# A change to a kernel

A Trainium2 kernel in raw Bass. Each change is traced through the code before it is run; then its result is given, and at the end why.

## The inputs

From the reference program:

~~~python
D_MODEL = 1024
BATCH = 1
SEQ = 256
DEPTH = 2
A_HEADS = 8
A_HEAD_DIM = 64
A_ROT_DIM = A_HEAD_DIM // 4
A_WIDTH = A_HEADS * A_HEAD_DIM
MOBA_BLOCK = 256
MOBA_TOPK = 3
MOBA_Q_CHUNK = 16
B_HEADS = 8
B_NOPE_DIM = 64
B_ROPE_DIM = 32
B_QK_DIM = B_NOPE_DIM + B_ROPE_DIM
B_V_DIM = 64
B_WIDTH = B_HEADS * B_V_DIM
B_Q_RANK = 384
B_KV_RANK = 256
ATTN_Q_BLOCK = 128
ROPE_THETA = 500000.0
N_BRANCH = 2
EPS = 1e-6
NEG = -1e30
D_FF = 2816
N_EXPERTS = 8
EXPERT_TOPK = 2
N_DENSE = (DEPTH + 1) // 2
N_MOE = DEPTH // 2
IN_SPLITS = (A_WIDTH, A_WIDTH, A_WIDTH, B_Q_RANK, B_KV_RANK, B_ROPE_DIM, N_BRANCH * D_MODEL)
IN_WIDTH = sum(IN_SPLITS)
SPLIT_IDX = tuple(int(v) for v in np.cumsum(IN_SPLITS)[:-1])
kernel_name = "hybrid_moba_mla_gated_moe_block"
_drawn_inputs = setup_inputs
def setup_inputs(seed: int = 0) -> dict:
    key = jax.random.key(seed)
    ks = jax.random.split(key, 24)
    f32 = jnp.float32
    def w(k, shape, fan_in):
        return jax.random.normal(k, shape, f32) * (fan_in ** -0.5)
    def g(k, shape):
        return 1.0 + 0.1 * jax.random.normal(k, shape, f32)
    return {
        "x": jax.random.normal(ks[0], (BATCH, SEQ, D_MODEL), f32),
        "attn_norm": g(ks[1], (DEPTH, D_MODEL)),
        "w_in": w(ks[2], (DEPTH, D_MODEL, IN_WIDTH), D_MODEL),
        "moba_q_norm": g(ks[3], (DEPTH, A_HEAD_DIM)),
        "moba_k_norm": g(ks[4], (DEPTH, A_HEAD_DIM)),
        "mla_cq_norm": g(ks[5], (DEPTH, B_Q_RANK)),
        "w_uq": w(ks[6], (DEPTH, B_Q_RANK, B_HEADS * B_QK_DIM), B_Q_RANK),
        "mla_ckv_norm": g(ks[7], (DEPTH, B_KV_RANK)),
        "w_ukv": w(ks[8], (DEPTH, B_KV_RANK, B_HEADS * (B_NOPE_DIM + B_V_DIM)), B_KV_RANK),
        "mla_q_norm": g(ks[9], (DEPTH, B_QK_DIM)),
        "mla_k_norm": g(ks[10], (DEPTH, B_QK_DIM)),
        "w_branch_a": w(ks[11], (DEPTH, A_WIDTH, D_MODEL), A_WIDTH),
        "w_branch_b": w(ks[12], (DEPTH, B_WIDTH, D_MODEL), B_WIDTH),
        "w_out": w(ks[13], (DEPTH, D_MODEL, D_MODEL), D_MODEL),
        "ffn_norm": g(ks[14], (DEPTH, D_MODEL)),
        "dense_w_gate_up": w(ks[15], (N_DENSE, D_MODEL, 2 * D_FF), D_MODEL),
        "dense_w_down": w(ks[16], (N_DENSE, D_FF, D_MODEL), D_FF),
        "router_w": w(ks[17], (N_MOE, D_MODEL, N_EXPERTS), D_MODEL),
        "expert_w_gate_up": w(ks[18], (N_MOE, N_EXPERTS, D_MODEL, 2 * D_FF), D_MODEL),
        "expert_w_down": w(ks[19], (N_MOE, N_EXPERTS, D_FF, D_MODEL), D_FF),
    }
def setup_inputs(seed=0):
    import zlib
    import numpy as np
    out = dict(_drawn_inputs(seed))
    spreads = {}
    factors = {}
    for name, (base, spread) in spreads.items():
        noise = np.random.default_rng([zlib.crc32(name.encode()), seed]).standard_normal(out[name].shape)
        drawn = base * np.exp(spread * noise) if base else spread * noise
        out[name] = __import__('jax').numpy.asarray(drawn.astype(out[name].dtype))
    for name, factor in factors.items():
        out[name] = (out[name] * factor).astype(out[name].dtype)
    return out
~~~

## The kernel

This version passes the check below. Parts that the changes do not touch are left out, as marked.

~~~python
import math
from contextlib import ExitStack
import numpy as np
import concourse.bass as bass
from concourse import mybir
F32 = mybir.dt.float32
F32R = mybir.dt.float32r
I32 = mybir.dt.int32
BF16 = mybir.dt.bfloat16
ALU = mybir.AluOpType
ACT = mybir.ActivationFunctionType
AX_X = mybir.AxisListType.X
P = 128
D = 1024
T = 256
NT = T // P
DT = D // P
# ... lines 18 to 28 left out
OFF_Q, OFF_K, OFF_V, OFF_LOW = 0, WIDTH, 2 * WIDTH, 3 * WIDTH
OFF_GATE = OFF_LOW + LOW
DFF = 2816
# ... lines 32 to 38 stand in the diff
FF = len(FF_W)
BLOCKS = tuple(w // P for w in FF_W)
BESIDE = ((0, 2), (2, 4), (4, DT))
# ... lines 42 to 45 left out
ON_ACT = tuple(range(16))
B_TURNS = range(4, 12)
B_PIECES = {k: slice((0, 4, 6)[k - 2], (4, 6, 8)[k - 2]) if k < 5 else slice(0) for k in range(2, 16)}
# ... lines 49 to 54 stand in the diff
KT_D = PIECE // STRIP
QUARTER = D // STRIPS
E_UNIT = STRIPS * 2 * PIECE
E_BLOCKS = E_UNIT // QUARTER
DN_UNITS = KT_D * STRIPS // E_BLOCKS
PER_ITEM = PIECES * (KT_E + DN_UNITS)
SLOTS = 12
assert KT_D * STRIP == PIECE and E_BLOCKS * DN_UNITS == KT_D * STRIPS
def gu_no(i, c, b):
    return KT_E * c + b if i == 0 else PER_ITEM * i + 12 * c + b - DN_UNITS
def dn_no(i, c, u):
    if c:
        return PER_ITEM * (i + 1) + u + (KT_E - DN_UNITS if i < NEXP - 1 else -DN_UNITS)
    return PER_ITEM * i + 2 * KT_E + u
def packed_experts(gate_up, down):
    e = gate_up.shape[0]
    g = gate_up.reshape(e, STRIPS, KT_E, STRIP, 2, STRIPS, PIECES, PIECE).transpose(0, 6, 2, 1, 3, 5, 4, 7)
# ... lines 72 to 77 stand in the diff
        return (n, n + 1) if n % 2 == 0 else ()
    return (n,) if n < 2 * HEADS else ()
MERGES = ((0, 0), (1, 0), (0, 1), (1, 1))
# ... lines 81 to 104 left out
def late_no(i, at, more=0):
# ... lines 106 to 135 left out
        both = lambda a, b: np.concatenate([a, b], 1).reshape(NT, P, rot).transpose(1, 0, 2).reshape(P, NT * rot)
# ... lines 137 to 145 left out
        self.bank, self.fill, self.free, self.done = bank, fill, free, done
# ... lines 147 to 149 left out
    def use(self, bank, evacs=1, fills=1):
# ... lines 151 to 157 left out
def trunk(nc, a, out, h_rows):
# ... lines 159 to 215 left out
    tile["route"] = banks.use(0)
    tile["rank"] = banks.use(2)
# ... lines 218 to 229 left out
    with ExitStack() as ctx:
        def sb(name, shape, dt=F32):
            return ctx.enter_context(nc.sbuf_tensor(name, shape, dt))
        def sem(name):
            return ctx.enter_context(nc.semaphore(name))
# ... lines 235 to 237 left out
        def over(name, shape, at, dt=F32R):
            return nc.alloc_sbuf_tensor_at(name, shape, dt, offset=at)
        ps = [ctx.enter_context(nc.psum_tensor(f"ps{b}", [P, 512], F32)) for b in range(8)]
# ... lines 241 to 253 left out
        MIX_COLS = 20224
        mix_at, mix = placed("mix", [P, MIX_COLS])
# ... lines 256 to 267 left out
        def con(name):
            return cst[:, CONST[name][0]:CONST[name][1]]
# ... lines 270 to 279 left out
        def part(n):
            top[0] += n
            return top[0] - n
# ... lines 283 to 320 left out
        o = part(CAP)
        meta_T = mix[:, o:o + CAP]
        o = part(6 * (ITEMS + 2))
        route = mix[:, o:o + 6 * (ITEMS + 2)].rearrange("p (q i) -> p q i", q=6)
        o = part(6)
        stage = mix[:, o:o + 6]
        o = part(3 * GROUPS)
# ... lines 328 to 344 stand in the diff
        units = [in_mix[3], in_mix[2], in_split[0], in_split[1], in_mix[1], in_mix[0]] + in_split[2:]
        xT = over("xT", [P, DT, T], hT_at, F32)
        e_act = over("e_act", [P, GROUPS, PIECE], hT_at, F32)
        eT = over("eT", [P, GROUPS, D // STRIPS], hT_at + 4 * DT * T, F32)
        hidT = [over("hidT_0", [P, GROUPS, PIECE], hT_at + 4 * (DT * T + GROUPS * D // STRIPS), F32),
                over("hidT_1", [P, GROUPS, PIECE], mix_at + 4 * hidT_1_at, F32)]
        x_rows, y_rows = (h[:, t, 0:GROUPS * QUARTER].rearrange("p (g c) -> p g c", g=GROUPS) for t in range(NT))
# ... lines 352 to 360 left out
        drained = [sem(f"bank{b}_drained") for b in range(8)]
# ... lines 362 to 402 left out
        unit_in = [sem(f"unit{r}_in") for r in range(SLOTS)]
        e_used = sem("e_used")
        gu_done = sem("gu_done")
        e_silu = sem("e_silu")
        hid_done = sem("hid_done")
        hidT_set = sem("hidT_set")
        y_done = sem("y_done")
# ... lines 410 to 412 left out
        eT_set = sem("eT_set")
# ... lines 414 to 423 left out
        rows_in = sem("rows_in")
        y_out = sem("y_out")
        rows_added = sem("rows_added")
        rows_landed = sem("rows_landed")
        route_exp = sem("route_exp")
# ... lines 429 to 434 stand in the diff
        staged = sem("staged")
        dve_step = sem("dve_step")
# ... lines 437 to 458 left out
        def _(sp):
# ... lines 460 to 490 left out
            def load_x(t):
                sp.dma_start(x[:, t, :], a["x"][0, t * P:(t + 1) * P, :]).then_inc(x_in[t], 16)
            def load_constants():
                sp.dma_start(cst[:, P:], a["consts"][:, P:]).then_inc(const_in, 16)
                at = 0
                for w, n in (("moba_q_norm", A_DIM), ("moba_k_norm", A_DIM), ("mla_q_norm", B_DIM), ("mla_k_norm", B_DIM)):
                    sp.dma_start(g_heads[:, :, at:at + n], a[w].partition_broadcast(P)).then_inc(heads_in, 16)
                    at += n
                sp.dma_start(ffn_col[:, :], a["ffn_cols"]).then_inc(ffn_col_in, 16)
                sp.dma_start(router[:, :, :], a["router_w"][0].rearrange("(k p) e -> p k e", p=P)).then_inc(router_in, 16)
            sp.dma_start(cst[:, 0:P], a["consts"][:, 0:P]).then_inc(ident_in, 16)
            load_x(0)
            for u, (kind, x0, x1, _) in enumerate(UNITS):
# ... lines 504 to 508 left out
                if u >= RAW:
                    sp.wait_ge(split, u - RAW + 1)
                if kind == "gu" and x0 == FF - 1:
                    for g in range(2):
                        sp.dma_start(one_of_two(raw[r], x1, g), beside(a["dense_w_gate_up"][0], x1, g)).then_inc(raw_in[r], 16)
                else:
                    k, c, src = source(kind, x0, x1)
                    sp.dma_start(raw[r][:, 0:k * c].rearrange("p (k c) -> p k c", k=k), rows(src)).then_inc(raw_in[r], 16)
            def filled_(*key):
                t_ = tile[key]
                sp.wait_ge(filled[t_.bank], t_.fill)
            def first_free(n):
# ... lines 521 to 526 left out
                elif n in (2, 3):
                    sp.wait_ge(split, NU + n - 3)
                elif n == 4:
                    t_ = tile["mT", DEPTH - 1, 1, 1]
                    sp.wait_ge(drained[t_.bank], t_.done)
                    sp.dma_start(g_row, a["ffn_norm"][DEPTH - 1].partition_broadcast(P)).then_inc(g_row_in, 16)
                elif n == 6:
                    sp.wait_ge(used, used_count[U["wo", DEPTH - 1, 1]])
                elif n == 9:
                    filled_("wo", DEPTH - 1, 1, 1)
            def load(n, e, place):
                if n < SLOTS:
                    first_free(n)
# ... lines 540 to 558 stand in the diff
                    sp.dma_start(units[at % SLOTS][:, :], a["experts"][e, at]).then_inc(unit_in[at % SLOTS], 16)
            sp.wait_ge(items_known, 1)
            last = sp.value_load(last_item[0:1, 0:1], min_val=NEXP - 1, max_val=ITEMS - 1)
            with sp.If(last > NEXP - 1):
                for k in range(1, PASSES):
                    load_late(k * NEXP, 0)
                    with sp.Fori(1, NEXP) as e:
                        load_late(e + k * NEXP, e)
        @block.tensor
        def _(pe):
            def fill(t):
                pe.wait_ge(drained[t.bank], t.free)
# ... lines 571 to 573 left out
            def evacuated(t):
                pe.wait_ge(drained[t.bank], t.done)
# ... lines 576 to 587 left out
            def own(parts, k, t):
# ... lines 589 to 923 left out
            def routing():
                r_ = tile["route"]
# ... lines 926 to 939 left out
                t_ = tile["rank"]
                start(t_)
                chosen, before, every = chosen_b, con("earlier").bitcast(BF16), con("ones").bitcast(BF16)
                bank = ps[t_.bank]
                n_ = tile["total"]
# ... lines 945 to 954 left out
                pe.matmul(bank[:, 8:16], before, chosen[:, 1, :], start=False, stop=True, skip_group_check=True).then_inc(filled[t_.bank], 1)
# ... lines 956 to 959 left out
                last.then_inc(filled[n_.bank], 1)
                for _ in range(10):
                    pe.matmul(ps[1][:, 0:2 * P], before, both, start=True, stop=True)
            def strip(q):
                return slice(STRIP * q, STRIP * (q + 1))
# ... lines 965 to 989 left out
            def gather_first():
                for b in range(4, 8):
                    pe.wait_ge(drained[b], bank_done[b])
                pe.wait_ge(first_sel, 1)
                for b in range(KT_E):
                    for t in range(NT):
                        for q in range(STRIPS):
                            at = QUARTER * q + STRIP * b
                            last = pe.matmul(ps[4 + b // 2][strip(q), (b % 2) * CAP:(b % 2 + 1) * CAP], x[:, t, at:at + STRIP],
# ... lines 999 to 1001 left out
            def gate_up_e(i, c):
                first = isinstance(i, int) and i + c == 0
                for b in range(KT_E):
# ... lines 1005 to 1031 stand in the diff
                unit = down_unit(i, c, u, arriving and blk == 0)
                at = (g % 2) * QUARTER
# ... lines 1034 to 1062 stand in the diff
                pe.matmul(ps[6][:, :], warm[:, 0:P], warm, start=True, stop=True)
            pe.wait_ge(ident_in, 16)
            pe.wait_ge(first_gain_in, 16)
# ... lines 1066 to 1078 left out
            for b in range(4):
                pe.wait_ge(drained[b], bank_done[b])
            for i in range(NEXP):
                gate_up_e(i, 0)
                if i:
                    down_e(i - 1, 1)
                else:
# ... lines 1086 to 1097 stand in the diff
                    for c in range(PIECES):
                        down_e(i, c)
        @block.scalar
        def _(act):
# ... lines 1102 to 1109 left out
            def copy_out(dst, t_, src):
                act.copy(dst, src).then_inc(drained[t_.bank], 1)
            def scaled_out(dst, t_, src, t):
                act.mul(dst, src, rs_x[:, t:t + 1]).then_inc(drained[t_.bank], 1)
# ... lines 1114 to 1118 left out
            def square(n, t):
                if n == 0:
                    act.wait_ge(x_in[t], 16)
                for half in range(2) if n else ():
                    t_ = tile["dense", t, half] if n == 2 else tile["wo", n // 2, t, half]
                    act.wait_ge(drained[t_.bank], t_.done)
# ... lines 1125 to 1143 left out
            def mixer(l):
# ... lines 1145 to 1163 left out
                for j, rs in enumerate(((0, 1), (2,), (3, 4))):
                    t_ = tile["lowT", l, j]
                    full(t_)
                    for n, r in enumerate(rs):
                        g = gain(l, "cq", r) if r < 3 else gain(l, "ckv", r - 3)
                        act.mul(lowT[0][:, r, :], ps[t_.bank][:, n * T:(n + 1) * T], g).then_inc(lowT_hi_set, 1)
# ... lines 1170 to 1265 left out
                for c in range(4):
                    for t in range(NT):
                        t_ = tile["gate", l, c, t]
                        act.wait_ge(drained[t_.bank], t_.done)
# ... lines 1270 to 1288 left out
            def turned_y(l, quad):
# ... lines 1290 to 1292 left out
                act.copy(yT[0][:, 4 * b + 2 * j:4 * b + 2 * j + 2, :], view(t_.bank, 2, T)).then_inc(yT_hi_set, 1)
# ... lines 1294 to 1357 left out
            def gathered_first():
                act.wait_ge(ffn_col_in, 16)
                for n, bank in enumerate((4, 6)):
                    act.wait_ge(first_rows, 2 * n + 1)
                    for m in range(2):
                        b = 4 * n + m
                        last = act.mul(eT[:, :, STRIP * b:STRIP * (b + 1)],
# ... lines 1365 to 1384 stand in the diff
                    else:
                        act.wait_ge(e_used, late_no(i, PER_ITEM))
                    at = (g % 2) * QUARTER
                    act.mul(y_rows[:, g, :], ps[6 + g // 2][:, at:at + QUARTER], gate_now[:, g:g + 1]).then_inc(y_out, 1)
            gathered_first()
            act.wait_ge(route_ready, 1)
            act.activation(r16[4], r16[0], ACT.Exp).then_inc(route_exp, 1)
            act.activation(ss_h[:, 0, :], r16[0].rearrange("p t e -> p (t e)"), ACT.Silu)
            keep_rows(1)
            act.dma_start(out[0].rearrange("(t p) c -> p t c", p=P), x[:, :, :]).then_inc(x_out, 16)
# ... lines 1395 to 1402 left out
            act.wait_ge(items_known, 1)
            last = act.value_load(last_item[0:1, 0:1], min_val=NEXP - 1, max_val=ITEMS - 1)
            with act.If(last > NEXP - 1):
                with act.Fori(NEXP, ITEMS) as i:
# ... lines 1407 to 1413 stand in the diff
            steps = [0]
            def step(ins):
                steps[0] += 1
                ins.then_inc(dve_step, 1)
                dve.wait_ge(dve_step, steps[0])
            def full(t_):
                dve.wait_ge(filled[t_.bank], t_.fill)
            def lo(u):
                q, m = u % SPLIT, SIZE[u]
                dve.wait_ge(hi_ready, u + 1)
                dve.tensor_tensor(w_lo[q][:, 0:m], raw[u % RAW][:, 0:m], w_hi[q][:, 0:m].bitcast(F32),
                                  ALU.subtract).then_inc(split, 1)
            def hT_low(n, t, halves=range(2)):
                for g in halves:
                    t_ = tile["hT", n, t, g]
                    dve.wait_ge(hT_hi_set, 16 * n + 8 * t + 4 * g + 4)
                    for m in range(4):
                        kt = 4 * g + m
                        cols = slice(t * P, (t + 1) * P)
                        dve.scalar_tensor_tensor(
                            out=hT_lo[:, kt, cols], in0=ps[t_.bank][:, m * P:(m + 1) * P], scalar=gain(*NORM_GAIN[n], kt),
                            in1=hT_hi[:, kt, cols].bitcast(F32), op0=ALU.mult, op1=ALU.subtract).then_inc(drained[t_.bank], 1)
# ... lines 1436 to 1468 left out
            def mixer(l):
# ... lines 1470 to 1476 left out
                for t in range(NT):
                    for j, (lo_, hi) in enumerate(((0, Q_RANK), (Q_RANK, Q_RANK + KV_RANK))):
                        t_ = tile[("cq", "ckv")[j], l, t]
                        dve.wait_ge(drained[t_.bank], t_.done)
                        dve.tensor_scalar(low[:, t, lo_:hi], low[:, t, lo_:hi], rs_low[:, 2 * t + j:2 * t + j + 1], None,
                                          ALU.mult).then_inc(low_scaled, 1)
                def sum_squares(w):
                    dve.wait_ge(sq_ready, 4 * l + w + 1)
                    dim = B_DIM if w >= 2 else A_DIM
                    dve.reduce_sum(ss_h[:, w, :], sq[w % 2][:, 0:NT * HEADS * dim].rearrange("p (h c) -> p h c", c=dim),
                                   AX_X).then_inc(sq_used, 1)
                def heads_a(w):
                    for t in range(NT):
                        t_ = tile["qk"[w], l, t]
                        dve.wait_ge(drained[t_.bank], t_.done)
                    for piece in head_pieces(l, w):
                        piece()
                def softmax_max(k):
# ... lines 1495 to 1498 left out
                    ins = dve.tensor_tensor(sc[:, k % 2, :], ps[t_.bank][:, 0:3 * P], con("mask"), ALU.add)
                    ins.then_inc(drained[t_.bank], 1)
                    dve.wait_ge(drained[t_.bank], t_.done)
# ... lines 1502 to 1506 left out
                    dve.scalar_tensor_tensor(out=neg_max[:, k % 2, :], in0=row_max[:, k % 2, :], scalar=-1.0, in1=rs_q,
                                             op0=ALU.mult, op1=ALU.mult).then_inc(max_ready, 1)
                lo(u0 + 8)
                if l == 0:
# ... lines 1511 to 1515 left out
                    dve.tensor_tensor(router[:, :, :], router[:, :, :], ffn.unsqueeze(2).broadcast_to([P, DT, NEXP]),
                                      ALU.mult).then_inc(router_set, 1)
# ... lines 1518 to 1617 left out
            def add_to_x(t, *key, halves=range(2)):
                for half in halves:
# ... lines 1620 to 1625 left out
                    dve.tensor_tensor(xs, xs, ps[t_.bank][:, :], ALU.add).then_inc(drained[t_.bank], 1)
            def dense():
                def hidden(j, t):
# ... lines 1629 to 1632 left out
                    dve.scalar_tensor_tensor(out=d_hid[:, t, 0:w], in0=ups, scalar=rs_x[:, t:t + 1],
                                             in1=d_act[:, t, 0:w], op0=ALU.mult, op1=ALU.mult).then_inc(d_hid_done, 1)
                def turned_low(j):
                    for t in range(NT):
# ... lines 1637 to 1639 left out
                        dve.tensor_tensor(parts[1], view((4 if j == 0 else 2) + t, BLOCKS[j], P), parts[0].bitcast(F32),
                                          ALU.subtract).then_inc(d_turned, 1)
# ... lines 1642 to 1653 left out
            def turned_x(t):
                t_ = tile["xT", t, 1]
                full(t_)
                dve.tensor_copy(xT[:, 4:8, t * P:(t + 1) * P], view(t_.bank, 4, P)).then_inc(drained[t_.bank], 1)
            def gained(t):
                dve.wait_ge(norm_rstd, 6 + t + 1)
                dve.scalar_tensor_tensor(out=h[:, t, :], in0=x[:, t, :], scalar=rs_x[:, t:t + 1], in1=g_row, op0=ALU.mult,
                                         op1=ALU.mult).then_inc(h_gained, 1)
            dve.memset(mix[:, o_qka:o_qka + T], 1.0).then_inc(warm_set, 1)
# ... lines 1663 to 1666 left out
            for part_, ready_, done in ((slice(0, LOW), first_hi_ready, first_split), (slice(LOW, 2 * LOW), hi_ready, split)):
                dve.wait_ge(ready_, 1)
                dve.tensor_tensor(w_lo[0][:, part_], raw[0][:, part_], w_hi[0][:, part_].bitcast(F32), ALU.subtract).then_inc(done, 1)
# ... lines 1670 to 1704 left out
            t_ = tile["route"]
            full(t_)
            lg, less, tmp16, chosen, ex = r16[0], r16[1], r16[2], r16[3], r16[4]
# ... lines 1708 to 1710 left out
            other = lg.unsqueeze(2).broadcast_to([P, NT, NEXP, NEXP])
            own = lg.unsqueeze(3).broadcast_to([P, NT, NEXP, NEXP])
# ... lines 1713 to 1717 left out
            dve.tensor_scalar(chosen_b, tmp16, TOPK - 0.5, None, ALU.is_lt).then_inc(sel_bits, 1)
# ... lines 1719 to 1722 left out
            r_ = tile["rank"]
            full(r_)
            dve.tensor_tensor(sign, sign, view(r_.bank, NT, NEXP), ALU.mult).then_inc(drained[r_.bank], 1)
            n_ = tile["total"]
            full(n_)
            step(dve.tensor_tensor(others, others, view(n_.bank, NT, NEXP), ALU.mult))
            dve.wait_ge(drained[r_.bank], r_.done)
            step(dve.tensor_tensor(route[:, 0:2, 1:1 + NEXP], sign, others, ALU.add))
            dve.wait_ge(norm_rstd, 8)
# ... lines 1732 to 1738 stand in the diff
            dve.tensor_tensor(lg, lg, r2[0].unsqueeze(2).broadcast_to([P, NT, NEXP]), ALU.subtract).then_inc(route_ready, 1)
            dve.wait_ge(drained[n_.bank], n_.done)
            slot_no = con("slot_no")
            def stage_item(staged_, column, n_staged):
                dve.tensor_copy(staged_, route[:, :, bass.ds(column, 1)].rearrange("p q i -> p (q i)")).then_inc(staged, 1)
                dve.wait_ge(staged, n_staged)
            def places_now(i, rows, gate):
# ... lines 1746 to 1748 left out
                dve.tensor_copy(gate_now, gate).then_inc(meta_now, 1)
# ... lines 1750 to 1755 left out
            def places_next(i):
                dve.wait_ge(meta_done, i + 1)
                dve.transpose(meta_T, ps[7][:, QUARTER:QUARTER + CAP]).then_inc(meta_turned, 1)
# ... lines 1759 to 1762 left out
            def one_hot(column, n_staged):
                stage_item(stage, column, n_staged)
                for t in range(NT):
                    dve.tensor_scalar(sel[:, t, :], slot_no, stage[:, t:t + 1], None, ALU.is_equal)
                both = stage[:, 2:6].rearrange("p (t m) -> p t m", t=NT).unsqueeze(2).broadcast_to([P, NT, STRIP // 2, 2])
# ... lines 1768 to 1775 stand in the diff
                for n, bank in enumerate((5, 7)):
                    dve.wait_ge(first_rows, 2 * n + 2)
                    for m in range(2):
                        b = 4 * n + 2 + m
                        last = dve.tensor_scalar(eT[:, :, STRIP * b:STRIP * (b + 1)],
                                                 ps[bank][:, m * CAP:(m + 1) * CAP].rearrange("p (g c) -> p g c", g=GROUPS),
# ... lines 1782 to 1802 stand in the diff
                    gathered(i + 1)
                hidden_e(i, 1)
            gathered_first()
            dve.wait_ge(route_exp, 1)
            step(dve.tensor_tensor(ex, ex, chosen, ALU.mult))
# ... lines 1808 to 1816 stand in the diff
                    last = dve.tensor_copy(route[:, 3 + 2 * t, at:at + NEXP], ex[:, t, :])
                return last
            def slots_of(k):
                at = 1 + k * NEXP
                return dve.scalar_tensor_tensor(out=route[:, 0:2, at:at + NEXP], in0=sign, scalar=float(-SLOT0[k]), in1=others,
                                                op0=ALU.add, op1=ALU.add)
# ... lines 1823 to 1837 stand in the diff
            places_now(NEXP - 1, rows_next, gate_next)
            last = dve.value_load(last_item[0:1, 0:1], min_val=NEXP - 1, max_val=ITEMS - 1)
            with dve.If(last > NEXP - 1):
                with dve.Fori(NEXP, ITEMS) as i:
                    one_hot(i + 1, i + 1)
# ... lines 1843 to 1849 left out
        def _(pool):
# ... lines 1851 to 1859 left out
            def norm_rs(n):
                for t in range(NT):
                    pool.wait_ge(norm_sq, 2 * n + t + 1)
                    pool.tensor_scalar(rs_x[:, t:t + 1], ms_x[:, t:t + 1], 1.0, EPS, ALU.mult, ALU.add).then_inc(norm_ms, 1)
                    pool.wait_ge(norm_ms, 2 * n + t + 1)
                    pool.tensor_tensor(rs_x[:, t:t + 1], rs_x[:, t:t + 1], half_neg[:, 0:1], ALU.pow).then_inc(norm_rstd, 1)
            def turn_gains(l):
# ... lines 1867 to 1876 left out
                pool.tensor_tensor(k_b, k_b, b[:, 0:B_NOPE], ALU.mult).then_inc(gains_turned, 1)
            norm_rs(0)
            for l in range(DEPTH):
# ... lines 1880 to 1888 left out
                for w in range(4):
                    if w == 2:
                        for t in range(NT):
                            t_ = tile["ckv", l, t]
                            pool.wait_ge(drained[t_.bank], t_.done)
# ... lines 1894 to 1902 left out
                if l + 1 < DEPTH:
                    norm_rs(2 * l + 2)
# ... lines 1905 to 1920 stand in the diff
            pool.wait_ge(x_out, 16)
            for i in range(1, NEXP):
# ... lines 1923 to 1925 left out
            pool.wait_ge(items_known, 1)
# ... lines 1927 to 1951 left out
~~~

## The check

Each version is built for the chip and then run in the instruction-level simulator with its race detector on. The run must end, and the outputs must be finite and agree with the reference within bounds. A version can fail by a data race, a semaphore race, a deadlock, NaN or inf, wrong values, a read of memory that it has not written, or a refusal by the build. The simulator fills memory that was never written with NaN and refuses most reads of bytes that still belong to an earlier tile.

## Change 1, to the kernel above

~~~diff
--- before.py
+++ after.py
@@ -32,7 +32,6 @@
 NEXP, TOPK = 8, 2
 CAP = 96
 PASSES = -(-T // CAP)
-SLOT0 = tuple(min(k * CAP, T - CAP) for k in range(PASSES))
 ITEMS = NEXP * PASSES
 FF_W = (512, 512, 512, 512, 512, 256)
 FF_AT = (0, 512, 1024, 1536, 2048, 2560)
@@ -49,6 +48,14 @@
 STRIPS = 4
 STRIP = P // STRIPS
 GROUPS = CAP // STRIP
+GROUPS_OF = (3, 2, 3, 3, 2, 3, 3, 2)
+G_BEFORE = tuple(sum(GROUPS_OF[:i]) for i in range(NEXP + 1))
+LATE_LESS = G_BEFORE[NEXP] - GROUPS * NEXP
+LEAST = STRIP * min(GROUPS_OF)
+SLOT0 = (0, LEAST, T - CAP)
+WIDE = [i for i in range(1, NEXP) if GROUPS_OF[i] == GROUPS]
+RANK_OF = {i: r for r, i in enumerate(WIDE + [i for i in range(1, NEXP) if i not in WIDE])}
+assert GROUPS_OF[0] == GROUPS and LEAST == CAP - STRIP and SLOT0[1] + CAP >= SLOT0[2]
 KT_E = D // P
 PIECES = 2
 PIECE = DFF // STRIPS // PIECES
@@ -72,6 +79,22 @@
     d = down.reshape(e, STRIPS, PIECES, KT_D, STRIP, STRIPS, QUARTER).transpose(0, 2, 3, 5, 1, 4, 6)
     d = d.reshape(e, PIECES, DN_UNITS, E_BLOCKS, P, QUARTER).transpose(0, 1, 2, 4, 3, 5)
     return np.ascontiguousarray(np.concatenate([g.reshape(e, -1, P, E_UNIT), d.reshape(e, -1, P, E_UNIT)], 1))
+def ordinary(i):
+    return isinstance(i, int) and i < NEXP
+def groups_of(i):
+    return GROUPS_OF[i] if ordinary(i) else GROUPS
+def groups_before(i):
+    return G_BEFORE[i] if ordinary(i) else i * GROUPS + LATE_LESS
+def stage_no(i, c, g):
+    if ordinary(i):
+        return 2 * G_BEFORE[i] + GROUPS_OF[i] * c + g + 1
+    return i * (2 * GROUPS) + (2 * LATE_LESS + GROUPS * c + g + 1)
+def stage_ahead(i, c, g):
+    if c:
+        return stage_no(i, 0, g)
+    if ordinary(i):
+        return stage_no(i - 1, 1, min(g, GROUPS_OF[i - 1] - 1))
+    return i * (2 * GROUPS) + 2 * LATE_LESS
 def scores_at(k):
     n = k + AHEAD
     if n < HEADS:
@@ -328,17 +351,21 @@
         gate_next, gate_kept, gate_now = (mix[:, o + GROUPS * j:o + GROUPS * (j + 1)] for j in range(3))
         o = part(16 * 5)
         r16 = [mix[:, o + 16 * j:o + 16 * j + 16].rearrange("p (t e) -> p t e", t=NT) for j in range(5)]
-        o = part(2 * 128)
+        o = o_r128 = part(2 * 128)
         r128 = [mix[:, o + 128 * j:o + 128 * j + 128].rearrange("p (t e j) -> p t e j", t=NT, e=NEXP) for j in range(2)]
         first_hot = mix[:, o:o + NT * CAP].rearrange("p (t c) -> p t c", t=NT)
+        o = part(NEXP * 3)
+        counts, ranks, window = (mix[:, o + NEXP * j:o + NEXP * (j + 1)] for j in range(3))
+        r49 = [mix[:, o_r128 + 64 * j:o_r128 + 64 * j + 49].rearrange("p (e j) -> p e j", e=NEXP - 1) for j in range(2)]
         o = part(16)
         r2 = [mix[:, o + 2 * j:o + 2 * j + 2] for j in range(8)]
         ints = -(-(mix_at + 4 * top[0]) // 32) * 32
         last_item = over("last_item", [1, 1], ints, I32)
         rows_next, rows_kept, rows_now = (over(n, [P, GROUPS], ints + 32 * (j + 1), I32)
                                           for j, n in enumerate(("rows_next", "rows_kept", "rows_now")))
+        order = over("order", [1, NEXP - 1], ints + 128, I32)
         o_units = o_ta - 4 * E_UNIT
-        assert ints + 128 <= mix_at + 4 * o_units
+        assert ints + 160 <= mix_at + 4 * o_units
         g_row = mix[:, o_ta:o_ta + D]
         in_mix = [over(f"m_unit{n}", [P, E_UNIT], mix_at + 4 * (o_units + E_UNIT * n), F32) for n in range(4)]
         in_split = [over(f"s_unit{n}", [P, E_UNIT], e_at + 4 * E_UNIT * n, F32) for n in range(8)]
@@ -429,6 +456,7 @@
         sel_bits = sem("sel_bits")
         route_ready = sem("route_ready")
         items_known = sem("items_known")
+        order_known = sem("order_known")
         first_sel = sem("first_sel")
         warm_set = sem("warm_set")
         sel_ready = sem("sel_ready")
@@ -540,19 +568,24 @@
                 else:
                     sp.wait_ge(e_used, n + 1 - SLOTS)
                 sp.dma_start(units[n % SLOTS][:, :], a["experts"][e, place]).then_inc(unit_in[n % SLOTS], 16)
-            def load_gate_up(i, c):
+            def load_gate_up(i, c, e):
                 for b in range(KT_E):
-                    load(gu_no(i, c, b), i, KT_E * c + b)
-            def load_down(i, c):
+                    load(gu_no(i, c, b), e, KT_E * c + b)
+            def load_down(i, c, e):
                 for u in range(DN_UNITS):
-                    load(dn_no(i, c, u), i, PIECES * KT_E + DN_UNITS * c + u)
-            for i in range(NEXP):
-                load_gate_up(i, 0)
-                if i:
-                    load_down(i - 1, 1)
-                load_gate_up(i, 1)
-                load_down(i, 0)
-            load_down(NEXP - 1, 1)
+                    load(dn_no(i, c, u), e, PIECES * KT_E + DN_UNITS * c + u)
+            expert = 0
+            load_gate_up(0, 0, expert)
+            load_gate_up(0, 1, expert)
+            load_down(0, 0, expert)
+            sp.wait_ge(order_known, 1)
+            for i in range(1, NEXP):
+                ahead, expert = expert, sp.value_load(order[0:1, RANK_OF[i]:RANK_OF[i] + 1], min_val=1, max_val=NEXP - 1)
+                load_gate_up(i, 0, expert)
+                load_down(i - 1, 1, ahead)
+                load_gate_up(i, 1, expert)
+                load_down(i, 0, expert)
+            load_down(NEXP - 1, 1, expert)
             def load_late(i, e):
                 for at in range(PER_ITEM):
                     sp.wait_ge(e_used, late_no(i, at, 1 - SLOTS))
@@ -1005,27 +1038,27 @@
                     unit = gate_up_unit(i, c, b)
                     if first and b % 2 == 0:
                         pe.wait_ge((first_act, first_dve)[b // 2 % 2], b // 4 + 1)
-                    for g in range(GROUPS):
+                    for g in range(groups_of(i)):
                         if first:
                             if b == 0 and g == 2:
                                 pe.wait_ge(first_dve, 1)
                         elif b == 0:
-                            pe.wait_ge(hid_done, i * (2 * GROUPS) + (GROUPS * (c - 1) + g + 1))
+                            pe.wait_ge(hid_done, stage_ahead(i, c, g))
                             if c == 0:
-                                pe.wait_ge(eT_set, i * GROUPS + (g + 1 - GROUPS))
+                                pe.wait_ge(eT_set, groups_before(i) + (g + 1 - GROUPS))
                         for gu in range(2):
                             for q in range(STRIPS):
                                 at = (2 * q + gu) * PIECE
                                 last = pe.matmul(ps[2 * g + gu][strip(q), 0:PIECE], eT[:, g, STRIP * b:STRIP * (b + 1)],
                                                  unit[:, at:at + PIECE], start=b == 0, stop=b == KT_E - 1, skip_group_check=True)
-                        if b == KT_E - 1 and g < GROUPS - 1:
+                        if b == KT_E - 1 and g < groups_of(i) - 1:
                             last.then_inc(gu_done, 1)
                     last.then_inc(e_used, 1)
                     if c == 1 and b == 1 and isinstance(i, int) and i < NEXP - 1:
                         if i == 0:
                             pe.wait_ge(meta_next, 1)
                         else:
-                            pe.wait_ge(y_out, i * GROUPS)
+                            pe.wait_ge(y_out, groups_before(i))
                         places(i + 2)
             def down_block(i, c, k, g, s, arriving):
                 u, blk = divmod(STRIPS * k + s, E_BLOCKS)
@@ -1034,29 +1067,38 @@
                 last = pe.matmul(ps[6 + g // 2][strip(s), at:at + QUARTER], hidT[c][:, g, STRIP * k:STRIP * (k + 1)],
                                  unit[:, blk * QUARTER:(blk + 1) * QUARTER], start=c + k == 0 and g % 2 == 0,
                                  stop=c == 1 and k == KT_D - 1, skip_group_check=True)
-                if g == GROUPS - 1 and blk == E_BLOCKS - 1:
+                if g == groups_of(i) - 1 and blk == E_BLOCKS - 1:
                     last.then_inc(e_used, 1)
                 return last
             def down_e(i, c):
+                n = groups_of(i)
                 for k in range(KT_D):
-                    for g in range(GROUPS):
+                    for g in range(n):
                         if k == 0:
-                            pe.wait_ge(hidT_set, i * (2 * GROUPS) + (GROUPS * c + g + 1))
+                            pe.wait_ge(hidT_set, stage_no(i, c, g))
                         if k == 0 and g == 0 and c == 0:
                             pe.wait_ge(meta_turned, min(i + 2, NEXP) if isinstance(i, int) else i + 1)
                             if isinstance(i, int) and i:
-                                pe.wait_ge(y_out, i * GROUPS)
+                                pe.wait_ge(y_out, groups_before(i))
                         for s in range(STRIPS):
                             last = down_block(i, c, k, g, s, g == 0)
-                        if c == 1 and k == KT_D - 1 and g == 1:
+                        if c == 1 and k == KT_D - 1 and g == n - 2:
                             last.then_inc(y_done, 1)
-            def down_by_group(i, c):
-                for g in range(GROUPS):
-                    pe.wait_ge(hidT_set, i * (2 * GROUPS) + (GROUPS * c + g + 1))
-                    for k in range(KT_D):
+            def down_last(i, c):
+                n = groups_of(i)
+                whole = STRIPS * KT_D // E_BLOCKS * E_BLOCKS - E_BLOCKS
+                apart = whole // STRIPS
+                for k in range(apart):
+                    for g in range(n):
+                        if k == 0:
+                            pe.wait_ge(hidT_set, stage_no(i, c, g))
+                        for s in range(STRIPS):
+                            down_block(i, c, k, g, s, g == 0)
+                for g in range(n):
+                    for k in range(apart, KT_D):
                         for s in range(STRIPS):
                             last = down_block(i, c, k, g, s, g == 0)
-                    if g == 1:
+                    if g == n - 2:
                         last.then_inc(y_done, 1)
             pe.wait_ge(warm_set, 1)
             for _ in range(12):
@@ -1086,12 +1128,12 @@
                     places(1)
                 gate_up_e(i, 1)
                 down_e(i, 0)
-            down_by_group(NEXP - 1, 1)
+            down_last(NEXP - 1, 1)
             pe.wait_ge(items_known, 1)
             last = pe.value_load(last_item[0:1, 0:1], min_val=NEXP - 1, max_val=ITEMS - 1)
             with pe.If(last > NEXP - 1):
                 with pe.Fori(NEXP, ITEMS) as i:
-                    pe.wait_ge(y_out, i * GROUPS)
+                    pe.wait_ge(y_out, groups_before(i))
                     places(i + 1)
                     for c in range(PIECES):
                         gate_up_e(i, c)
@@ -1365,20 +1407,23 @@
                                        ps[bank][:, m * CAP:(m + 1) * CAP].rearrange("p (g c) -> p g c", g=GROUPS), ffn_col[:, b:b + 1])
                     last.then_inc(first_act, 1)
             def silu_e(i, c):
-                for g in range(GROUPS):
-                    if g < GROUPS - 1:
-                        act.wait_ge(gu_done, i * 4 + (2 * c + g + 1))
+                n = groups_of(i) - 1
+                ahead = 2 * (G_BEFORE[i] - i) if ordinary(i) else i * (2 * GROUPS - 2) + 2 * LATE_LESS
+                for g in range(groups_of(i)):
+                    if g < n:
+                        act.wait_ge(gu_done, ahead + (n * c + g + 1))
                     elif isinstance(i, int):
                         act.wait_ge(e_used, gu_no(i, c, KT_E - 1) + 1)
                     else:
                         act.wait_ge(e_used, late_no(i, KT_E * c + KT_E - 1, 1))
                     if not (isinstance(i, int) and i + c == 0):
-                        act.wait_ge(hidT_set, i * (2 * GROUPS) + (GROUPS * (c - 1) + g + 1))
+                        act.wait_ge(hidT_set, stage_ahead(i, c, g))
                     act.activation(e_act[:, g, :], ps[2 * g][:, 0:PIECE], ACT.Silu).then_inc(e_silu, 1)
             def results(i):
                 act.wait_ge(meta_now, i + 1)
-                for g in range(GROUPS):
-                    if g < GROUPS - 1:
+                n = groups_of(i)
+                for g in range(n):
+                    if g < n - 1:
                         act.wait_ge(y_done, i + 1)
                     elif isinstance(i, int):
                         act.wait_ge(e_used, dn_no(i, 1, DN_UNITS - 1) + 1)
@@ -1407,7 +1452,7 @@
                     for c in range(PIECES):
                         silu_e(i, c)
                     results(i)
-            act.wait_ge(rows_added, last * (16 * GROUPS) + 16 * GROUPS)
+            act.wait_ge(rows_added, last * (16 * GROUPS) + 16 * (GROUPS + LATE_LESS))
             act.copy(r2[0], r2[1])
         @block.vector
         def _(dve):
@@ -1732,7 +1777,7 @@
             for t in range(NT):
                 last = dve.tensor_scalar(first_hot[:, t, :], con("slot_no"), route[:, t, 1:2], rs_x[:, t:t + 1], ALU.is_equal, ALU.mult)
             last.then_inc(first_sel, 1)
-            dve.reduce_max(r2[3][:, 0:1], ps[n_.bank][:, 0:8], AX_X).then_inc(drained[n_.bank], 1)
+            dve.tensor_copy(counts, ps[n_.bank][:, 0:NEXP]).then_inc(drained[n_.bank], 1)
             dve.tensor_tensor(lg, raw_lg, rs_x.unsqueeze(2).broadcast_to([P, NT, NEXP]), ALU.mult).then_inc(drained[t_.bank], 1)
             dve.wait_ge(drained[t_.bank], t_.done)
             step(dve.reduce_max(r2[0], lg, AX_X))
@@ -1768,8 +1813,8 @@
                 dve.tensor_copy(meta_w.rearrange("p t (k m) -> p t k m", m=2), both).then_inc(sel_ready, 1)
             def gathered(i):
                 dve.wait_ge(e_used, gu_no(i - 1, 1, KT_E - 1) + 1 if isinstance(i, int) else late_no(i, 0))
-                dve.wait_ge(rows_in, i * (16 * GROUPS))
-                for g in range(GROUPS):
+                dve.wait_ge(rows_in, 16 * (G_BEFORE[i + 1] - GROUPS) if ordinary(i) else i * (16 * GROUPS) + 16 * LATE_LESS)
+                for g in range(groups_of(i)):
                     dve.transpose(eT[:, g, :], x_rows[:, g, :]).then_inc(eT_set, 1)
             def gathered_first():
                 dve.wait_ge(ffn_col_in, 16)
@@ -1782,21 +1827,25 @@
                                                  ffn_col[:, b:b + 1], None, ALU.mult)
                     last.then_inc(first_dve, 1)
             def hidden_e(i, c):
-                for g in range(GROUPS):
-                    n = i * (2 * GROUPS) + (GROUPS * c + g + 1)
+                for g in range(groups_of(i)):
+                    n = stage_no(i, c, g)
                     dve.wait_ge(e_silu, n)
                     dve.tensor_tensor(e_act[:, g, :], e_act[:, g, :], ps[2 * g + 1][:, 0:PIECE], ALU.mult).then_inc(hid_done, 1)
                     dve.wait_ge(hid_done, n)
                     dve.transpose(hidT[c][:, g, :], e_act[:, g, :]).then_inc(hidT_set, 1)
+            def one_hot_next(i):
+                expert = dve.value_load(order[0:1, RANK_OF[i]:RANK_OF[i] + 1], min_val=1, max_val=NEXP - 1)
+                one_hot(expert + 1, i + 1)
             def item(i):
                 if 0 < i < NEXP - 1:
-                    one_hot(i + 2, i + 2)
+                    one_hot_next(i + 1)
                 hidden_e(i, 0)
                 if i:
                     places_now(i - 1, rows_kept, gate_kept)
                 else:
                     places_next(0)
-                    one_hot(2, 2)
+                    dve.wait_ge(order_known, 1)
+                    one_hot_next(1)
                 if i < NEXP - 1:
                     keep_places(i)
                     places_next(i + 1)
@@ -1808,9 +1857,6 @@
             step(dve.reduce_sum(r2[1], ex, AX_X))
             step(dve.reciprocal(r2[2], r2[1]))
             step(dve.tensor_tensor(ex, ex, r2[2].unsqueeze(2).broadcast_to([P, NT, NEXP]), ALU.mult))
-            step(dve.tensor_scalar(r2[4][:, 0:1], r2[3][:, 0:1], float(CAP), float(ITEMS - NEXP), ALU.is_gt, ALU.mult))
-            step(dve.tensor_scalar(r2[5][:, 0:1], r2[4][:, 0:1], float(NEXP - 1), None, ALU.add))
-            dve.tensor_copy(last_item[0:1, 0:1], r2[5][0:1, 0:1]).then_inc(items_known, 1)
             def gates_of(k):
                 at = 1 + k * NEXP
                 for t in range(NT):
@@ -1823,15 +1869,37 @@
             step(gates_of(0))
             one_hot(1, 1)
             gained(1)
-            for k in range(1, PASSES - 1):
-                slots_of(k)
-                gates_of(k)
-            k = PASSES - 1
-            at = 1 + k * NEXP
-            step(slots_of(k))
+            n = NEXP - 1
+            more, same = r49
+            count = counts[:, 1:]
+            other, own = count.unsqueeze(1).broadcast_to([P, n, n]), count.unsqueeze(2).broadcast_to([P, n, n])
+            below = con("lower8").rearrange("p (e j) -> p e j", e=NEXP)[:, 1:, 1:]
+            dve.tensor_tensor(more, other, own, ALU.is_gt)
+            step(dve.tensor_tensor(same, other, own, ALU.is_equal))
+            step(dve.tensor_tensor(same, same, below, ALU.mult))
+            step(dve.tensor_tensor(more, more, same, ALU.add))
+            rank = ranks[:, 1:]
+            step(dve.reduce_sum(rank, more, AX_X))
+            dve.memset(window[:, 0:1], float(STRIP))
+            dve.tensor_scalar(window[:, 1:], rank, len(WIDE) - 0.5, float(STRIP), ALU.is_lt, ALU.mult)
+            step(dve.tensor_tensor(more, rank.unsqueeze(1).broadcast_to([P, n, n]),
+                                   slot_no[:, 0:n].unsqueeze(2).broadcast_to([P, n, n]), ALU.is_equal))
+            step(dve.tensor_tensor(more, more, slot_no[:, 1:NEXP].unsqueeze(1).broadcast_to([P, n, n]), ALU.mult))
+            step(dve.reduce_sum(rank, more, AX_X))
+            dve.tensor_copy(order[0:1, :], rank[0:1, :]).then_inc(order_known, 1)
+            step(dve.tensor_scalar(window, window, 0.5, None, ALU.subtract))
+            step(dve.tensor_tensor(counts, counts, window, ALU.subtract))
+            step(dve.reduce_max(r2[3][:, 0:1], counts, AX_X))
+            step(dve.tensor_scalar(r2[4][:, 0:1], r2[3][:, 0:1], float(LEAST + 1), float(ITEMS - NEXP), ALU.is_gt, ALU.mult))
+            step(dve.tensor_scalar(r2[5][:, 0:1], r2[4][:, 0:1], float(NEXP - 1), None, ALU.add))
+            dve.tensor_copy(last_item[0:1, 0:1], r2[5][0:1, 0:1]).then_inc(items_known, 1)
+            slots_of(2)
+            gates_of(2)
+            at = 1 + NEXP
+            step(slots_of(1))
+            step(dve.tensor_tensor(chosen, route[:, 0:2, at:at + NEXP], window.unsqueeze(1).broadcast_to([P, NT, NEXP]), ALU.is_gt))
             for t in range(NT):
-                last = dve.scalar_tensor_tensor(out=route[:, 3 + 2 * t, at:at + NEXP], in0=route[:, t, at:at + NEXP],
-                                                scalar=float(k * CAP - SLOT0[k]) - 0.5, in1=ex[:, t, :], op0=ALU.is_gt, op1=ALU.mult)
+                last = dve.tensor_tensor(route[:, 3 + 2 * t, at:at + NEXP], chosen[:, t, :], ex[:, t, :], ALU.mult)
             step(last)
             for i in range(NEXP):
                 item(i)
@@ -1905,16 +1973,16 @@
             def fetch(i):
                 pool.wait_ge(meta_next, i + 1)
                 if i > 1:
-                    pool.wait_ge(eT_set, GROUPS * (i - 1))
-                for g in range(GROUPS):
+                    pool.wait_ge(eT_set, groups_before(i) - GROUPS)
+                for g in range(groups_of(i)):
                     pool.indirect_dma_start(x_rows[:, g, :], None, h_quarters,
                                             bass.IndirectOffsetOnAxis(rows_next[:, g:g + 1], 0)).then_inc(rows_in, 16)
             def add_rows(i):
                 if i:
-                    pool.wait_ge(rows_added, 16 * GROUPS * i)
+                    pool.wait_ge(rows_added, 16 * groups_before(i))
                 pool.sem_inc(rows_landed, 1)
-                for g in range(GROUPS):
-                    pool.wait_ge(y_out, GROUPS * i + g + 1)
+                for g in range(groups_of(i)):
+                    pool.wait_ge(y_out, groups_before(i) + g + 1)
                     pool.indirect_dma_start(out_quarters, bass.IndirectOffsetOnAxis(rows_now[:, g:g + 1], 0), y_rows[:, g, :], None,
                                             compute_op=ALU.add).then_inc(rows_added, 16)
             pool.wait_ge(h_out, 16 * NT)
~~~

### Trace

1. The hunks, in order.
 - Constants: `SLOT0` becomes (0, 64, 160). `GROUPS_OF`=(3,2,3,3,2,3,3,2), `G_BEFORE`=(0,3,5,8,11,13,16,19,21), `LATE_LESS`=-3, `LEAST`=64, and `RANK_OF` maps 2,3,5,6 to 0..3 and 1,4,7 to 4..6.
 - Helpers: `stage_no`, `stage_ahead`, `groups_before`.
 - Scratch: `counts`, `ranks`, `window`, `r49` (over `r128`) and `order` at ints+128.
 - Semaphore `order_known`.
 - SP: experts 1..7 are loaded through `order`.
 - PE: group loops, the waits on `hid_done`, `eT_set`, `y_out` and `hidT_set`, `y_done` at `g == n - 2`, and `down_last`.
 - ACT: `silu_e`, `results` and the final `rows_added` wait.
 - DVE: `counts`, the expert ordering, windows and gates, `gathered`, `hidden_e`, `one_hot_next`.
 - Pool: `fetch`, `add_rows`.

2. Stage counts. `hid_done` rises G_i per piece. Item 1, c=0, g=0 gives 2*3+1=7, after item 0's six. Item 4, c=1, g=1 gives 22+2+2=26, and `G_BEFORE[5]`=13 doubles to 26. A late item 8 starts at 48-6+1=43, after 42. All three agree.

3. Does `stage_ahead` protect group 2 after a narrow item? For item 2, g=2, it waits for stage_no(1,1,1)=10, the whole of item 1. Banks 4 and 5 and `e_act[:, 2]` were last used by item 0, so both are free. A late item waits for 6i-6, everything before it.

4. `gu_done` rises G_i-1 per piece. Before item 4 that is 2*(11-4)=14, and items 0..3 give 4+2+4+4=14. Late item 8: 32-6=26=2*(21-8). The last group instead waits on `e_used`, which `last.then_inc(e_used, 1)` raises after the final group.

5. `eT_set` and `rows_in` skip item 0. Item 1, g=0 waits for 3+1-3=1. `gathered(1)` needs 16*(5-3)=32, two fetches. Late item 8 needs 384-48=336=16*21, and 18+3 fetches have then been made. The final `rows_added` for last=7 is 336+48-48=336, which is 21 adds. `fetch(2)` waits for 5-3=2 transposes, those of item 1.

6. SP order. PIECE=352, KT_D=11, DN_UNITS=4. The first three calls load numbers 0..15 and 16..19, then the loop's turn i=1 loads 20..27, 28..31 (item 0's second down piece), 32..39 and 40..43, still consecutive. Could `sp.wait_ge(order_known, 1)` hang? `order` is produced after `gathered_first`, `route_exp`, `one_hot(1, 1)` and `gained(1)`. None of these needs unit 20, and `g_row` is loaded at n=4, before the wait. No cycle appears.

7. Could writing `r49` race with PE reading `first_hot`, which shares `o_r128`? DVE's `gathered_first` waits for `first_rows` at 2*1+2=4, the last of banks 4..7, before any r49 write. The reads are finished.

8. The ordering arithmetic. `more` plus `same*below` gives unique ranks 0..6 if `lower8` is strictly lower; its table is left out. The second `more` has row r equal to expert ids where rank is r, and its sum is the expert. Each dependent read follows a `step`; `more` (is_gt) precedes a stepped instruction on the same FIFO engine. `order` is copied to int32 and read only after `order_known`. For DVE that wait is in item 0.

9. Windows. Ranks 0..3 go to wide items and get 32; the others get 0. `window-0.5` makes the overflow test counts-window+0.5 > 65, so counts ≥ 97 for wide and ≥ 65 for narrow. Pass 1 slots are rank-64, accepted above window-0.5: rank ≥ 96 or ≥ 64. Pass 2 begins at 160, where pass 1 ends. No row is doubled or missed. `chosen` is overwritten only after `ex*chosen`.

10. Space. Scratch grows by 24 columns, and `order` takes 28 bytes below ints+160. `o_ta` is left out, so the total cannot be formed.

11. Next, `y_done` and the banks. Group g accumulates in `ps[6 + g // 2]` at `(g % 2) * QUARTER`. Groups 0 and 1 therefore share bank 6, and group 2 is in bank 7. The old increment came at `g == 1`, when bank 6 was complete.

12. For a narrow item n=2, so the increment comes at `g == 0`. Take item 1 in `down_e(1, 1)`, k=10. PE finishes strips 0..3 of group 0 in ps[6][:, 0:256] and raises `y_done` to 2. It then issues group 1's four matmuls into ps[6][strip(s), 256:512], covering all four quadrants.

13. Does anything hold ACT back meanwhile? In `results(1)`, g=0 satisfies `g < n - 1`, so it waits for `y_done` ≥ 2 and then runs `act.mul(y_rows[:, 0, :], ps[6][:, 0:256], ...)`. `meta_now` ≥ 2 comes from `places_now(1)`, which follows `hidden_e(2, 0)` and so depends on gate_up_e(2,0), ahead of this down projection on PE. The `e_used` (or late `rows_landed`-type) wait in the partly hidden lines concerns only g=n-1 or the reuse of y rows. Nothing printed makes ACT wait for group 1's matmuls before g=0.

14. Could ACT be busy with silu_e(2,1)? PE's gate_up_e(2,1) at b=1 waits for `y_out` ≥ G_BEFORE[2]=5, which needs both results of item 1. So `results(1)` comes first on ACT, and ACT is ready for `y_done`. PE writes bank 6 with no order against ACT's read of bank 6 in the same quadrants. The Trainium skill's PSUM page makes any two engines on one bank and quadrant a collision even at disjoint columns; disjoint halves do not help.

15. The same holds for item 4, and for item 7 in `down_last`. There n=2, `apart`=33//4=8, and after group 0's k=8..10 the increment fires while group 1 still has twelve matmuls for bank 6. Unit accounting there is sound: block 32 ends unit 2, and blocks 33..43 are unit 3.

16. Wide items keep n-2=1 and stay clean. In bank 7, `places` still waits for `y_out` and `down_e` for `meta_turned`. Late items use n=3.

17. Weighing. Counts, loads, windows and ordering close. The unordered ACT read against PE writes in bank 6 is met at item 1, the first narrow item, on every routing of tokens. The bytes are disjoint, so values would probably agree in a simulator; the forecast rests on the race check seeing the bank conflict. Expected first failure: a PSUM bank race in item 1's `results`.

Verdict before the run: it fails with a data race (chance of passing: 17 in 100).

### Result

The version failed with a data race.

~~~text
PsumBankConflict: PSUM bank conflict (core 0): Activation READ(ps6) and the earlier PE WRITE(ps6) both use PSUM bank 6, partitions 0-31, and nothing orders them: the earlier instruction is PE instruction #4069 and engine Activation is only synchronized with PE instructions through #4068.
Prior Instruction I-6591 :  PE Matmult out=[dt.float32@ps6_set+256:[[512, 32], [1, 256]]] in=[dt.float32@s_unit3_71_set+1792:[[2816, 128], [1, 256]], dt.float32@hidT_1_80_set+672:[[1056, 128], [1, 32]]] start_tensor_calc=False stop_tensor_calc=True tile_size=(128, 32) tile_position=(0, 0) 
Current Instruction I-11942 : ACT Activation wait:S[y_done]>=2 out=[dt.float32@h_scaled_set+1024:[[2048, 128], [1, 256]]] in=[dt.float32@ps6_set:[[512, 128], [1, 256]], 0, dt.float32@mix_set+1576:[[20224, 128], [1, 1]], 0] func=ActivationFunctionType.Identity  update:S[y_out]++1
~~~

## Trying a fix

Steps 12 and 13 found it: PE #4069 writes ps6_set+256, group 1, while ACT's `y_done`>=2 orders it only through #4068. Both results of a two-group item need its final `e_used` count; waiting there covers `down_last` too and leaves `y_done` counts intact.

~~~diff
--- before.py
+++ after.py
@@ -1424,5 +1424,5 @@
                 n = groups_of(i)
                 for g in range(n):
-                    if g < n - 1:
+                    if g < n - 1 and n == GROUPS:
                         act.wait_ge(y_done, i + 1)
                     elif isinstance(i, int):
~~~

For items 1, 4 and 7 ACT now reads bank 6 only after the last matmul of group 1, which raises `e_used` to `dn_no(i, 1, DN_UNITS - 1) + 1`. PE reaches that matmul without needing these results, so no cycle arises. Items with three groups keep their early wait, and each item still raises `y_done` once. The remaining risk is a later fault in item 2 onwards or in the windows' values, hidden by the early stop. Chance of passing: 86 in 100.

The patched version passed the check.

The pass confirms that waiting for the final `e_used` count closes the reported conflict, on simulated runs only, since the patched version was not run on a chip. It cures the fault: in items 1, 4 and 7 both reads follow every matmul into bank 6. Nothing that was allowed is given up there: the overlap of the first result with the second group's matmuls was itself the conflict in bank 6.

## Why change 1 failed

The rule comes from the message and the PSUM page of the Trainium skill: two engines on the same bank and quadrant must be ordered, disjoint columns included. By that page a chip whose accesses overlap raises the error and the read mostly returns wrong data; not run. Before the change every item had three groups, and the increment at `g == 1` came when bank 6 was complete.

The trace in hindsight. The forecast of the trace was right, and steps 11 to 14 decided it. One aside in step 13 is false: it speaks of partly hidden lines and a `rows_landed`-type wait, but `results` is printed whole. Its waits are `meta_now`, `y_done` for `g < n - 1`, and `e_used` for the last group only, so the conclusion stands. Step 15's extension to items 4 and 7 follows from the same code, but no message reports it; the patched version covers them because all items share `results`. Its pass also shows no fault in the counts, windows and ordering on the inputs checked. Step 6 rests partly on the left-out `first_free` lines, step 7 on the unseen `first_rows` increments, and step 8 on the `lower8` table.

To carry over. When a change varies the number of groups and moves an early completion increment, list for each count which groups share a PSUM bank, and check that no matmul to the reader's bank and quadrants follows the increment unordered, even in other columns.
